# A change to a kernel

A Trainium2 kernel in raw Bass. Each change is traced through the code before it is run; then its result is given, and at the end why.

## The inputs

From the reference program:

~~~python
D_MODEL = 2048
BATCH = 1
SEQ = 256
DEPTH = 1
DEC_BATCH = 8
DEC_SEQ = 4
PAST_LEN = 2048
PAGE_SIZE = 128
MIX_A = D_MODEL // 2
MIX_B = D_MODEL - MIX_A
A_HEAD = 64
A_HEADS = MIX_A // A_HEAD
A_DECAY_RANK = 64
A_ICL_RANK = 64
A_GATE_RANK = 128
A_GN_EPS = A_HEAD * 1e-5
B_HEADS = 4
B_DV = MIX_B // B_HEADS
B_DQK = B_DV // 2
B_CONV = 4
B_CHUNK = 64
PEER_HEADS = 8
PEER_NKEYS = 128
PEER_NEXP = PEER_NKEYS * PEER_NKEYS
PEER_DKEY = 256
PEER_TOPK = 16
PEER_BLOCK = 128
NORM_EPS = 1e-6
A_SHIFT_COLS = 3 * MIX_A + A_DECAY_RANK + A_ICL_RANK + A_GATE_RANK
B_QK_COLS = 2 * B_HEADS * B_DQK
B_REST_COLS = 2 * MIX_B + 2 * B_HEADS
N_IN = A_SHIFT_COLS + B_QK_COLS + B_REST_COLS
A_SPLITS = (MIX_A, 2 * MIX_A, 3 * MIX_A, 3 * MIX_A + A_DECAY_RANK, 3 * MIX_A + A_DECAY_RANK + A_ICL_RANK)
B_SPLITS = (MIX_B, 2 * MIX_B, 2 * MIX_B + B_HEADS)
kernel_name = 'hybrid_rwkv7_mlstm_peer_step'
~~~

The reference program's inputs, by name, type and shape:

~~~text
x_prompt: float32 [1, 256, 2048]
x_sample: float32 [8, 4, 2048]
c_prompt: float32 [1, 2048]
c_sample: float32 [8, 2048]
state_rwkv_shift: float32 [1, 8, 3328]
state_rwkv_wkv: float32 [1, 8, 16, 64, 64]
state_mlstm_conv: float32 [1, 8, 3, 1024]
state_mlstm_C: float32 [1, 8, 4, 128, 256]
state_mlstm_n: float32 [1, 8, 4, 128]
state_mlstm_m: float32 [1, 8, 4]
w_ada: float32 [1, 2048, 12288]
b_ada: float32 [1, 12288]
norm_mix_g: float32 [1, 2048]
w_in: float32 [1, 2048, 6408]
a_mu: float32 [1, 3328]
a_w0: float32 [1, 1024]
a_w2: float32 [1, 64, 1024]
a_a0: float32 [1, 1024]
a_a2: float32 [1, 64, 1024]
a_g2: float32 [1, 128, 1024]
a_kk: float32 [1, 1024]
a_ka: float32 [1, 1024]
a_rk: float32 [1, 16, 64]
a_lnw: float32 [1, 1024]
a_lnb: float32 [1, 1024]
b_conv_w: float32 [1, 4, 1024]
b_conv_b: float32 [1, 1024]
b_ig_bias: float32 [1, 4]
b_fg_bias: float32 [1, 4]
b_norm_g: float32 [1, 1024]
w_out: float32 [1, 2048, 2048]
norm_ffn_g: float32 [1, 2048]
peer_wq: float32 [1, 2048, 2048]
peer_keys: float32 [1, 2, 8, 128, 128]
peer_u: float32 [1, 16384, 2048]
peer_v: float32 [1, 16384, 2048]
w_ada_final: float32 [2048, 4096]
b_ada_final: float32 [4096]
norm_final_g: float32 [2048]
~~~

## The kernel

This version passes the check below. Parts that the changes do not touch are left out, as marked.

~~~python
import math
from contextlib import ExitStack
import numpy as np
import concourse.bass as bass
from concourse import mybir
F32 = mybir.dt.float32
F32R = mybir.dt.float32r
U32 = mybir.dt.uint32
ALU = mybir.AluOpType
ACT = mybir.ActivationFunctionType
AX = mybir.AxisListType
P = 128
D = 2048
KT = D // P
TP, NB, TS = 256, 8, 4
SM = NB * TS
N = TP + SM
NS = NB + 1
# ... lines 19 to 21 left out
SHIFT = 3 * MIX + 256
AT = SHIFT // P
BH, DQK, DV = 4, 128, 256
# ... lines 25 to 29 left out
PH, NK, TOPK = 8, 128, 16
# ... lines 31 to 42 left out
PRM, PRM_N = columns([
# ... lines 44 to 49 left out
M_MODS = M_CST0 + CST0_N
# ... lines 51 to 62 left out
QUARTER = NK // 4
# ... lines 64 to 66 left out
M_ACTS = M_H2HI + KT * N
M_VACT = M_ACTS + 2 * QUARTER * N
M_PICKT = M_VACT + 8 * N
M_X1 = 45200
M_HOT = M_X1 + KT * N
GATE_TOKENS = 12
HOT_TOKENS = GATE_TOKENS // 3
# ... lines 74 to 76 left out
M_TMP = M_HOT + 3 * HOT_TOKENS * 2 * NK
# ... lines 78 to 132 left out
    def link(self, ins):
        self.n = self.n + 1
        ins.then_inc(self.sem, 1)
        self.eng.wait_ge(self.sem, self.n)
def build(nc, T):
    ctx = ExitStack()
    with ctx:
        kept = ctx.enter_context(nc.sbuf_tensor("kept", [P, M_BASE], F32))
        staged = ctx.enter_context(nc.sbuf_tensor("staged", [P, ARENA - M_BASE], F32))
        ps = [ctx.enter_context(nc.psum_tensor(f"bank{i}", [P, 512], F32)) for i in range(8)]
        sems = {}
        def S(name):
            if name not in sems:
                sems[name] = ctx.enter_context(nc.semaphore(name))
            return sems[name]
        def words(at, *dims, rows=P, first=0):
            mem, at = (kept, at) if at < M_BASE else (staged, at - M_BASE)
            v = mem[first:first + rows, at:at + math.prod(dims)]
            if len(dims) > 1:
                names = "abcd"[:len(dims)]
                v = v.rearrange(f"p ({' '.join(names)}) -> p {' '.join(names)}", **dict(zip(names[1:], dims[1:])))
            return v
# ... lines 155 to 158 left out
        def prm(name, i=None, n=1, rows=P, first=0):
            at, size = PRM[name]
            return words(M_PRM + at + (i or 0), n if i is not None else size, rows=rows, first=first)
        def aux(name, *dims, rows=P):
            return words(M_AUX + AUX[name][0], *(dims or (AUX[name][1],)), rows=rows)
        def over(v, axis, n):
            v = v.unsqueeze(axis)
            return v.broadcast_to([n if i == axis else d for i, d in enumerate(v.shape)])
        ident, ones, iota = cst0("ident"), cst0("ones"), cst0("iota")
        blk = cst1("blk")
        mods = words(M_MODS, 8, KT, NS)
        SH_A, SC_A, G_A, SH_C, SC_C, G_C, SH_F, SC_F = range(8)
# ... lines 171 to 300 left out
        best = words(M_VACT + 9 * PH * TOPK, 3, PH, TOPK)
# ... lines 302 to 308 left out
        xo = x1
        ysq = words(M_ACTS, KT, N)
        yn = words(M_ACTS + KT * N, KT, N)
        rms3 = words(M_ACTS + 2 * KT * N, 2, N)
        gain3 = words(M_ACTS + 2 * KT * N + 2 * N, KT, NS)
# ... lines 314 to 322 left out
        ring_lo = parts("ring_lo", M_RING, RING_SLOTS, D)
        hi_front = [parts("hi_front0", q5, D), parts("hi_front1", M_ADAS, D)]
        hi_peer = parts("hi_peer", M_HI2, 2, D)
        h_hi, h_lo = parts("h_hi", q5 + D, KT, N), parts("h_lo", M_H, KT, N)
        assert q5 + D + KT * N <= za
# ... lines 328 to 331 left out
        def samp(v):
            names = " ".join("xyz"[:len(v.shape) - 2])
            return v[..., TP:N].rearrange(f"p {names} (b t) -> p {names} b t", t=TS)
# ... lines 335 to 341 left out
        SEG = QUARTER
        segments = [("u", 0), ("u", 1), ("v", 0), ("u", 2), ("v", 1), ("u", 3), ("v", 2), ("v", 3)]
        n_end = n_p + len(segments) * SEG
# ... lines 345 to 350 left out
        def acts_split_n(n):
            s = (n - n_p) // SEG
            return SEG * sum(what == "v" for what, _ in segments[:s]) + (n - n_p) % SEG
        def hi_slot(n):
            return hi_front[n % 2] if n < n_ada1 else hi_peer[:, n % 2]
# ... lines 356 to 362 stand in the diff
        HI_ORDER = [0, 1, 2, 4] + [kt for b in range(3, KT - 3, 2) for kt in (b, b + 3)] + [13, 15]
        def xn_made(kt):
            return XN_ORDER.index(kt) + 1
        def h2_high(kt):
            at = HI_ORDER.index(kt)
# ... lines 368 to 371 left out
        def head_rows(f, n=8):
            return slice(64 + 32 * (f // 4), 64 + 32 * (f // 4) + n)
        PART = [slice(64 * e, 64 * e + 64) for e in range(2)]
        QUAD = [slice(32 * e, 32 * e + 32) for e in range(4)]
# ... lines 376 to 387 left out
        ada_order = [SC_A, SH_A, G_A, SH_C, SC_C, G_C, SH_F, SC_F]
# ... lines 389 to 399 left out
        def _(sp):
            def load(n, src, i=0, wait=True):
                if wait:
                    sp.wait_ge(used, i * RING_SLOTS + (n - RING_SLOTS + 1))
                sp.dma_start(ring[n % RING_SLOTS], src).then_inc(landed[n % RING_SLOTS], 16)
            def ada(j):
                part = ada_order[j]
                w, at = (T["w_ada"], part * D) if part < 6 else (T["w_adaf"], (part - 6) * D)
                for b in range(4):
                    for q in range(4):
                        n = ada_tile(j, b) + q
                        src = w[q * 512:(q + 1) * 512, at + b * 512:at + (b + 1) * 512]
                        if n >= RING_SLOTS:
                            sp.wait_ge(used, n - RING_SLOTS + 1)
                        sp.dma_start(ring[n % RING_SLOTS].rearrange("p (k c) -> p k c", k=4),
                                     src.rearrange("(k p) c -> p k c", p=P)).then_inc(landed[n % RING_SLOTS], 16)
            def tiles(n, src, count, at=0):
                with sp.Fori(0, count // RING_SLOTS) as i:
                    for j in range(RING_SLOTS):
                        load(n + j, src[bass.ds(i * RING_SLOTS + (at + j), 1)].rearrange("o p c -> (o p) c"), i)
            def load_gates(q, i, slot):
                sp.wait_ge(S("gates_applied"), i * 2 + (8 * (q - 1) + slot + 1))
                at = bass.ds(i * (2 * CHUNK * QUARTER) + slot * CHUNK * QUARTER, CHUNK * QUARTER)
                sp.dma_start(gates_in[slot], gates_dram[q - 1][:, at]).then_inc(S(f"gates_in{slot}"), 16)
            for j in range(2):
                ada(j)
            tiles(n_z, T["w_in"], 24, AT)
            tiles(n_z + 24, T["w_in"], 24)
            for j in range(2):
                load(n_z + 48 + j, T["w_in"][24 + j])
            for j in range(2, 8):
                ada(j)
            tiles(n_wo, T["w_out"], KT)
            tiles(n_q, T["w_q"], KT)
            v_dram = T["peer_v"].rearrange("(a b) d -> b a d", b=NK)
            for s, (what, q) in enumerate(segments):
                n0 = n_p + s * SEG
                if s == 3:
                    for slot in range(2):
                        sp.wait_ge(S(f"gates_stored{slot}"), 16 * (2 * GATE_BODIES + 1))
                if what == "u" and q < 2:
                    tiles(n0, T["peer_u"], SEG, q * QUARTER)
                elif what == "u":
                    with sp.Fori(0, SEG // 8) as i:
                        for j in range(8):
                            load(n0 + j, T["peer_u"][bass.ds(i * 8 + (q * QUARTER + j), 1)].rearrange("o p c -> (o p) c"),
# ... lines 446 to 448 left out
                else:
                    for half in range(2):
                        with sp.Fori(0, SEG // 16) as i:
                            for j in range(8):
                                n = n0 + half * SEG // 2 + j
                                src = v_dram[bass.ds(i * 16 + (q * QUARTER + 2 * j), 2), :,
                                             half * D // 2:(half + 1) * D // 2]
                                sp.wait_ge(used, i * 8 + (n - RING_SLOTS + 1))
                                sp.dma_start(ring[n % RING_SLOTS].rearrange("p (b d) -> p b d", b=2),
# ... lines 458 to 468 stand in the diff
                                ("hot_done", 3), ("gelu_done", 4), ("gates_copied", 3), ("gates_stored0", 16),
                                ("gates_stored1", 16), ("g_mul", 3), ("x1_squared", 1), ("gates_applied", 2)):
                pool.sem_inc(S(name), count)
            def store_c(h):
                pool.wait_ge(S("upd_used"), (h + 1) * NS)
                pool.dma_start(T["c_s"][h], cring[:, h % 2]).then_inc(S(f"c_stored{h % 2}"), 16)
                pool.dma_start(T["c_p"][h], c_out[:, h % 2]).then_inc(S(f"cp_stored{h % 2}"), 16)
            def lo(n, i=0):
                for c in range(2):
                    cols = slice(c * D // 2, (c + 1) * D // 2)
# ... lines 479 to 481 left out
            def lo_tiles(n, count):
                with pool.Fori(0, count // RING_SLOTS) as i:
# ... lines 484 to 489 left out
            for h in range(BH):
                if h >= 2:
                    pool.wait_ge(S(f"c_stored{h % 2}"), 16)
                pool.dma_start(cring[:, h % 2], T["c0"][h]).then_inc(S(f"c_landed{h % 2}"), 16)
                if h >= 1:
                    store_c(h - 1)
                if h == 1:
                    pool.dma_start(T["m_all"], mo).then_inc(S("small_stored"), 16)
                    pool.dma_start(T["conv_all"], cvo).then_inc(S("small_stored"), 16)
                    pool.dma_start(T["shift_all"], sho).then_inc(S("small_stored"), 16)
            store_c(BH - 1)
            pool.wait_ge(S("c_new"), BH)
            pool.dma_start(T["n_all"], n_out).then_inc(S("n_stored"), 16)
# ... lines 503 to 506 left out
            for p in range(PAIRS):
# ... lines 508 to 512 left out
                for i in range(LEVELS):
# ... lines 514 to 519 left out
                    if p == 0 and (i == 3 or i == 4):
                        half = slice(4 * (i - 3), 4 * (i - 3) + 4)
                        pool.wait_ge(S("ops_ready"), 4)
                        pool.tensor_tensor(k[:, half], r[:, half], k[:, half], ALU.mult).then_inc(S("rk_made"), 1)
                if p == 0:
                    pool.wait_ge(S("rk_made"), 2)
                    pool.tensor_tensor(k, k, over(prm("rk"), 2, N), ALU.mult).then_inc(S("rk_ready"), 1)
            pool.wait_ge(S("y_sum"), CH - 2)
            pool.dma_start(wkv_s, T["wkv0"]).then_inc(S("wkv_landed"), 16)
# ... lines 529 to 535 left out
            pool.dma_start(T["wkv_p"], state).then_inc(S("wkv_stored"), 16)
            pool.wait_ge(S("wkv_new"), MT)
            pool.dma_start(T["wkv_s"], wkv_s).then_inc(S("wkv_stored"), 16)
            pool.wait_ge(S("wkv_stored"), 32)
            pool.wait_ge(S("gated"), MT)
            pool.dma_start(x1, T["x"]).then_inc(S("reloaded"), 16)
            pool.dma_start(keys, T["keys"]).then_inc(S("reloaded"), 16)
# ... lines 543 to 548 left out
            for kt in H2_POOL:
                h2_kt = h2[:, kt, 0:TP]
                pool.wait_ge(S("xn_ready"), xn_made(kt))
                pool.tensor_scalar(h2_kt, h2_kt, mods[:, SH_C, kt, 0:1], None, ALU.add).then_inc(S("pool_shift"), 1)
                if kt > H2_POOL[0]:
                    pool_low(kt - 2)
            pool_low(H2_POOL[-1])
            for j in range(1, RING_SLOTS):
                lo(n_q + j)
# ... lines 558 to 563 stand in the diff
                return pe.matmul(out, lhsT, rhs, start=start, stop=stop)
            def turn(out, in_):
                return pe.transpose(out, in_, ident[0:in_.shape[0], 0:in_.shape[0]])
            def norm_sum(sq, first, bank, parts, step=0):
                for kt in range(parts):
                    if kt == 0 or step:
                        pe.wait_ge(S("squares"), first + kt * step)
                    mm = matmul(ps[bank][:, 0:N], ones, sq[:, kt, :], kt == 0, kt == parts - 1)
                mm.then_inc(S("square_sum"), 1)
# ... lines 573 to 663 left out
            pe.wait_ge(S("exp_done"), 2)
# ... lines 665 to 1025 left out
            pe.wait_ge(S("squares"), 1 + KT)
            matmul(ps[2][:, 0:N], ones, x1sq[:, 0, :], True, False)
            pe.wait_ge(S("x1_squared"), KT + 1)
            matmul(ps[2][:, 0:N], ones, x1sq[:, 1 + (KT - 1) % 2, :], False, True).then_inc(S("square_sum"), 1)
# ... lines 1030 to 1053 left out
            def u_segment(s, q):
                n0 = n_p + s * SEG
                def u_tile(i, j):
                    pe.wait_ge(S("gelu_done"), i * 4 + (q * SEG + j + 1))
                    if q >= 2:
                        pe.wait_ge(S("out_taken"), 16 * (q - 1) - 8 + j + 1)
                    dense(n0 + j, h2_hi, h2_lo, i, j)
                if q == 1:
# ... lines 1062 to 1068 left out
                    with pe.Fori(0, GATE_BODIES) as i:
                        for j in range(4):
                            pe.wait_ge(S("gelu_done"), i * 4 + (q * SEG + 4 + j + 1))
# ... lines 1072 to 1079 left out
            def v_tile(n, i, first, last, taken, gelus=None):
# ... lines 1081 to 1087 left out
                for dt, e in turns:
# ... lines 1089 to 1092 left out
                    if first and e == 0 and taken is not None:
                        pe.wait_ge(S("out_taken"), taken + (dt + 1))
                    cols = slice((e * 8 + dt) * P, (e * 8 + dt + 1) * P)
# ... lines 1096 to 1101 left out
            def v_segment(s, q):
                n0 = n_p + s * SEG
                for half in range(2):
                    n = n0 + half * SEG // 2
                    before = 16 * q + 8 * half - 8
                    for j in range(4):
                        v_tile(n + j, 0, j == 0, False, before if before >= 0 else None,
                               min(q + 2, 4) * SEG if j == half == 0 and s < 7 else None)
                    with pe.Fori(1, 3) as i:
# ... lines 1111 to 1113 left out
                        v_tile(n + j, 3, False, j == 3, None)
            for s, (what, q) in enumerate(segments):
                if what == "u":
                    u_segment(s, q)
                else:
# ... lines 1119 to 1125 stand in the diff
            eps = prm("eps", 0)
            def activate(out, in_, func, **kw):
                return act.activation(out, in_, func, **kw)
            def copy(out, in_):
                return act.activation(out, in_, ACT.Copy)
            def root(out, in_, scale, bias):
                return act.activation(out, in_, ACT.Sqrt, bias=bias, scale=scale)
# ... lines 1133 to 1150 stand in the diff
            def ada_store(j):
                act.wait_ge(S("ada_turned"), parts_turned(j))
                copy(mods[:, ada_order[j]].rearrange("p k s -> p (k s)"),
                     turn_bank(j)[:, 0:KT * NS]).then_inc(S("mods_raw"), 1)
            pending = [(j, q) for j in range(2, 8) for q in range(4)]
# ... lines 1156 to 1164 left out
            def hi(n, i=0):
# ... lines 1166 to 1168 left out
                for c in range(2):
                    cols = slice(c * D // 2, (c + 1) * D // 2)
                    copy(hi_slot(n)[:, cols], ring[n % RING_SLOTS][:, cols]).then_inc(S("hi_ready"), 1)
            def split_hi(src, dst, half, name):
                copy(dst[:, half * 8:(half + 1) * 8], src[:, half * 8:(half + 1) * 8]).then_inc(S("act_hi"), 1)
            act.dma_start(craw, T["c"]).then_inc(S("cond_in"), 16)
            act.dma_start(words(M_PRM, PRM_N), T["prm"]).then_inc(S("const_in"), 16)
            act.dma_start(words(M_CST0, CST0_N), T["cst0"]).then_inc(S("const_in"), 16)
            act.dma_start(words(M_CST1, CST1_N), T["cst1"]).then_inc(S("const_in"), 16)
            for half in range(2):
                act.dma_start(xT[:, half * 8:(half + 1) * 8], T["x"][:, half * 8:(half + 1) * 8]).then_inc(S("const_in"), 16)
            for name, src, dst in (("n0", T["n0"], aux("n0")), ("m0", T["m0"], aux("m0", rows=BH)),
                                   ("conv", T["conv0"], aux("conv")), ("shift", T["shift0"], aux("shift")),
                                   ("wg", T["w_g"], aux("wg")), ("w2", T["w2"], aux("w2")), ("a2", T["a2"], aux("a2")),
                                   ("g2", T["g2"], aux("g2"))):
                act.dma_start(dst, src).then_inc(S("aux_in"), 16)
            act.wait_ge(S("cond_in"), 16)
            activate(csig, craw, ACT.Sigmoid).then_inc(S("cond_sig"), 1)
            act.wait_ge(S("const_in"), 80)
            for kt in range(KT):
                ins = activate(xsq[:, kt, :], xT[:, kt, :], ACT.Square)
            ins.then_inc(S("squares"), 1)
# ... lines 1191 to 1195 left out
            for b in range(4):
# ... lines 1197 to 1201 left out
                kts = slice(4 * b, 4 * b + 4)
# ... lines 1203 to 1205 left out
                act.wait_ge(S("h_ready"), 2 * b + 1)
# ... lines 1207 to 1209 left out
                act.wait_ge(S("h_ready"), 2 * b + 2)
                copy(h_hi[:, kts, TP:N], hT[:, kts, TP:N]).then_inc(S("act_hi"), 1)
# ... lines 1212 to 1215 left out
            with act.Fori(0, 2) as i:
                for j in range(4):
# ... lines 1218 to 1221 left out
                    copy(zqs[:, j % 2, :, 3:7], ps[j % 2][:, TP:N].rearrange("p (b t) -> p b t", t=TS)).then_inc(S("z_free"), 1)
# ... lines 1223 to 1225 left out
                    activate(conv[:, 1, 0:TP + 56], conv[:, 0, 0:TP + 56], ACT.Sigmoid).then_inc(S("sig_ready"), 1)
# ... lines 1227 to 1237 left out
            act.wait_ge(S("exp_arg"), 1)
            chain.link(activate(row["t"], row["t"], ACT.Exp, scale=-1.0))
            activate(row["t"], row["t"], ACT.Ln, bias=ones[0:BH, 0:1]).then_inc(S("exp_done"), 1)
            act.wait_ge(S("exp_arg"), 2)
            activate(row["em"], row["m"], ACT.Exp, scale=-1.0)
            activate(row["ws"], row["ws"], ACT.Exp)
            activate(row["wi"][:, 0:SM], row["wi"][:, 0:SM], ACT.Exp).then_inc(S("exp_done"), 1)
            zxs = zx[:, :, TP + 1:ZXW].rearrange("p s (b t) -> p s b t", t=5)
            shift0 = aux("shift", AT, NB)
            def take_z(i, j, n):
# ... lines 1248 to 1252 left out
                copy(zxs[:, j % 2, :, 1:5], ps[j % 2][:, TP:N].rearrange("p (b t) -> p b t", t=TS)).then_inc(S("z_free"), 1)
# ... lines 1254 to 1262 left out
            activate(low[:, 1, :], low[:, 1, :], ACT.Sigmoid).then_inc(S("low_ready"), 1)
# ... lines 1264 to 1270 left out
            def decays(h):
                act.wait_ge(S("d_ready"), h + 1)
                activate(dd[:, 0, 0:TP + P], dd[:, 0, 0:TP + P], ACT.Exp, scale=-1.0)
                activate(dd[0:SM, 0, TP + P:DW], dd[0:SM, 0, TP + P:DW], ACT.Exp, scale=-1.0).then_inc(S("d_exp"), 1)
            decays(0)
            for h in range(BH):
                act.wait_ge(S("num_used"), h + 1)
                activate(hsq, hh, ACT.Square).then_inc(S("hsq_ready"), 1)
# ... lines 1279 to 1284 left out
                root(rec[:, 1, :], ps[5][:, 0:N], 1.0 / DV, eps).then_inc(S("ms_root"), 1)
# ... lines 1286 to 1290 left out
            for f in range(MT):
                for q, dst, bias in ((0, sig, "w0"), (1, B, "a0")):
                    act.wait_ge(S("low_sum"), 2 * f + q + 1)
                    activate(dst[:, f, :], ps[2 * q + f % 2][:, 0:N], ACT.Sigmoid, bias=prm(bias, f)).then_inc(S("low_used"), 1)
            act.wait_ge(S("kk_sum"), 1)
            root(headed, ps[4][64:128, 0:N], 1.0, prm("zero", 0, rows=64, first=64)).then_inc(S("kk_root"), 1)
# ... lines 1297 to 1304 left out
            activate(ar[:, :, 0, :], sig, ACT.Exp, scale=rate).then_inc(S("decays_ready"), 1)
            activate(ar[:, :, 1, :], lg, ACT.Exp, scale=rate).then_inc(S("decays_ready"), 1)
            act.wait_ge(S("k_new"), 1)
            activate(kd, lg, ACT.Exp, scale=-rate).then_inc(S("decays_ready"), 1)
# ... lines 1309 to 1378 left out
            for f in range(MT):
# ... lines 1380 to 1382 left out
                activate(tn[:, f % 2, :], ymix[:, f, :], ACT.Square).then_inc(S("ysq_ready"), 1)
                act.wait_ge(S("var_sum"), f + 1)
                root(hrt[:, f % 2, :], ps[f % 2][:, 0:N], 1.0 / AHD, prm("gneps", 0)).then_inc(S("var_root"), 1)
# ... lines 1386 to 1391 left out
            for half in range(2):
                split_hi(ymix, y_hi, half, "y")
            with act.Fori(0, KT // 4) as i:
                for j in range(4):
                    act.wait_ge(used, i * 4 + (n_wo + j + 1))
                    act.wait_ge(S("out_free"), i * 4 + (j + 3))
                    activate(x1sq[:, 1 + j % 2, :], x1[:, bass.ds(i * 4 + j, 1)].rearrange("p o n -> p (o n)"), ACT.Square
                             ).then_inc(S("x1_squared"), 1)
                    hi(n_wo + j + 2, i)
            norm_root(rms2, 2, 2)
            for at, kt in enumerate(HI_ORDER):
                if at == 2:
                    act.wait_ge(S("h_ready"), 9)
# ... lines 1405 to 1408 left out
                else:
                    act.wait_ge(S("xn_ready"), xn_made(kt))
                    activate(h2_hi[:, kt, 0:TP], h2[:, kt, 0:TP], ACT.Identity, bias=mods[:, SH_C, kt, 0:1]
                             ).then_inc(S("act_hi"), 1)
            with act.Fori(0, KT // 4) as i:
# ... lines 1414 to 1417 left out
            for b in range(3):
                w = P if b < 2 else SM
                act.wait_ge(S("scores"), b + 1)
                for q in range(4):
                    ins = copy(sc[0:w, b, 4 * q:4 * q + 4].rearrange("p g k -> p (g k)"), ps[4 * (b % 2) + q][0:w, :])
# ... lines 1423 to 1429 stand in the diff
                        hi(n0 + j + 2, i)
# ... lines 1431 to 1436 stand in the diff
                        act.wait_ge(S("g_mul"), i * 12 + (3 * j + e + 4))
                        copy(stage[j % 2][:, :, e * HOT_TOKENS:(e + 1) * HOT_TOKENS, :],
                             ps[4 + e][:, 0:HOT_TOKENS * NK].rearrange("p (t q k) -> p q t k", q=4, k=QUARTER)[:, 1:4]
                             ).then_inc(S("gates_copied"), 1)
# ... lines 1441 to 1445 left out
                if s == 1:
                    for j in range(4):
                        tile(0, j)
                    with act.Fori(0, GATE_BODIES) as i:
                        for j in range(4):
                            tile(i, 4 + j)
# ... lines 1452 to 1473 stand in the diff
            link = chain.link
            tt = dve.tensor_tensor
            stt = dve.scalar_tensor_tensor
            def ts(out, in_, s1, s2, op0, op1=None):
                if op1 is None:
                    return dve.tensor_scalar(out, in_, s1, None, op0)
                return dve.tensor_scalar(out, in_, s1, s2, op0, op1)
# ... lines 1481 to 1499 stand in the diff
                    dve.wait_ge(S("act_hi"), HI_BASE[name] + half + 1)
                    if name == "h":
                        dve.wait_ge(S("gates_ready"), half + 1)
                    tt(dst[:, kts], src[:, kts], hi[:, kts].bitcast(F32), ALU.subtract).then_inc(S("act_split"), 1)
# ... lines 1504 to 1506 left out
            dve.wait_ge(S("norm_root"), 1)
            link(dve.reciprocal(rms[:, 1, :], rms[:, 0, :]))
# ... lines 1509 to 1512 left out
            link(stt(out=gain, in0=mods[:, SC_A], scalar=1.0, in1=over(prm("gmix"), 2, NS), op0=ALU.add, op1=ALU.mult))
            for kt in range(KT):
                stt(out=hT[:, kt, 0:TP], in0=xT[:, kt, 0:TP], scalar=gain[:, kt, 0:1], in1=rms[:, 1, 0:TP],
                    op0=ALU.mult, op1=ALU.mult)
            hs = samp(hT)
            link(tt(hT[:, :, TP:N], xT[:, :, TP:N], over(rms[:, 1, TP:N], 1, KT), ALU.mult))
            link(tt(hs, hs, over(gain[:, :, 1:], 3, TS), ALU.mult))
            for b in range(4):
                kts = slice(4 * b, 4 * b + 4)
                m = mods[:, SH_A, kts]
                dve.wait_ge(S("mods_raw"), 2 + b)
                tt(m, m, over(prm("bada", SH_A * KT + 4 * b, 4), 2, NS), ALU.add).then_inc(S("h_ready"), 1)
                dve.wait_ge(S("h_ready"), 2 * b + 1)
                tt(hs[:, kts], hs[:, kts], over(mods[:, SH_A, kts, 1:], 3, TS), ALU.add).then_inc(S("h_ready"), 1)
                for kt in range(4 * b, 4 * b + 4):
                    dve.wait_ge(S("act_hi"), HI_BASE["h"] + 5 * b + kt % 4 + 1)
                    stt(out=h_lo[:, kt, 0:TP], in0=hT[:, kt, 0:TP], scalar=mods[:, SH_A, kt, 0:1],
                        in1=h_hi[:, kt, 0:TP].bitcast(F32), op0=ALU.add, op1=ALU.subtract).then_inc(S("act_split"), 1)
                dve.wait_ge(S("act_hi"), HI_BASE["h"] + 5 * b + 5)
                tt(h_lo[:, kts, TP:N], hT[:, kts, TP:N], h_hi[:, kts, TP:N].bitcast(F32), ALU.subtract
# ... lines 1533 to 1537 left out
            for is_k in range(2):
                scale = 1.0 if is_k == 0 else DQK ** -0.5
# ... lines 1540 to 1561 left out
            stt(out=row["t"], in0=row["f"], scalar=-1.0, in1=row["f"], op0=ALU.mult, op1=ALU.max).then_inc(S("exp_arg"), 1)
            dve.wait_ge(S("exp_done"), 1)
# ... lines 1564 to 1575 left out
            dve.tensor_copy(mo, row["m"][:, TP - 1:N:TS]).then_inc(S("exp_arg"), 1)
# ... lines 1577 to 1692 left out
            dve.reciprocal(headed, headed).then_inc(S("kk_inverse"), 1)
# ... lines 1694 to 1721 left out
            for p in range(PAIRS):
# ... lines 1723 to 1730 left out
                def add_bank(dst, q, bank):
                    tt(heads(dst, q), heads(dst, q), ps[bank][:, :].rearrange("p (h t) -> p h t", h=8),
                       ALU.add).then_inc(S("t_added"), 1)
                dve.wait_ge(S("eye_set"), p + 1)
                dve.wait_ge(S("masked_ready"), LEVELS * p + 1)
                for q in range(2):
                    tt(heads(Tt, q), heads(Tt, q), heads(mk[0], q), ALU.add).then_inc(S("t_added"), 1)
# ... lines 1738 to 1754 left out
                for fh in range(2):
                    fs = slice(4 * fh, 4 * fh + 4)
                    for j in range(2):
# ... lines 1758 to 1764 left out
                        tt(Mt[:, fs, j, :], src[:, :, L:2 * L], over(eye, 1, 4), ALU.add).then_inc(S("mr_done"), 1)
# ... lines 1766 to 1777 left out
            for e, dst in enumerate((Btok_s, vtok_s2)):
                dve.tensor_copy(dst.rearrange("p h x -> p (h x)"), ps[e][:, 256:512]).then_inc(S("tok_done"), 1)
# ... lines 1780 to 1798 left out
            for fi in range(2):
                dve.wait_ge(S("wkv_sum"), fi + 1)
                for g in range(4):
                    s_f = wkv_s[:, 2 * g + fi]
                    tt(s_f, s_f, ps[(0, 1, 4, 5)[g]][:, :].rearrange("p (b i) -> p b i", b=NB), ALU.add).then_inc(S("wkv_added"), 1)
                    dve.wait_ge(S("wkv_added"), 4 * fi + g + 1)
                    tt(s_f, s_f, over(cen_s[:, 2 * g + fi, :], 2, AHD), ALU.mult).then_inc(S("wkv_new"), 1)
            for f in range(MT):
                dve.wait_ge(S("mean_sum"), f + 1)
                stt(out=ymix[:, f, :], in0=ps[f % 4][:, 0:N], scalar=-1.0 / AHD, in1=ymix[:, f, :], op0=ALU.mult,
                    op1=ALU.add).then_inc(S("centred"), 1)
# ... lines 1810 to 1833 left out
            with dve.Fori(0, KT // 4) as i:
                chain.n = i * 4 + base
                for j in range(4):
                    dve.wait_ge(S("x1_squared"), i * 4 + (j + 1))
                    dve.wait_ge(S("squares"), i * 4 + (j + 1))
                    tt(sums, sums, x1sq[:, 1 + (j + 1) % 2], ALU.add).then_inc(S("squares"), 1)
# ... lines 1840 to 1849 left out
            dve.wait_ge(S("norm_root"), 2)
            link(dve.reciprocal(ps[3][:, 0:N], rms2[:, 0, :]))
            def h2_low(kt):
                dve.wait_ge(S("act_hi"), h2_high(kt))
                stt(out=h2_lo[:, kt, 0:TP], in0=h2[:, kt, 0:TP], scalar=mods[:, SH_C, kt, 0:1],
                    in1=h2_hi[:, kt, 0:TP].bitcast(F32), op0=ALU.add, op1=ALU.subtract).then_inc(S("act_split"), 1)
            def h2_row(kt):
                stt(out=h2[:, kt, 0:TP], in0=x1[:, kt, 0:TP], scalar=gain2[:, kt, 0:1], in1=ps[3][:, 0:TP],
                    op0=ALU.mult, op1=ALU.mult).then_inc(S("xn_ready"), 1)
            lows = list(H2_DVE)
            for at, kt in enumerate(XN_ORDER):
                h2_row(kt)
                if at == 1:
                    link(tt(h2[:, :, TP:N], h2[:, :, TP:N], over(ps[3][:, TP:N], 1, KT), ALU.mult))
                    tt(h2s, h2s, over(mods[:, SH_C, :, 1:], 3, TS), ALU.add).then_inc(S("h_ready"), 1)
# ... lines 1865 to 1913 left out
            dve.memset(best[2 * SM:P, 2], 0.0).then_inc(S("exp_arg"), 1)
            dve.wait_ge(S("exp_done"), 3)
# ... lines 1916 to 1928 left out
            def hot_rows(i, j, e):
                token = i * (4 * GATE_TOKENS) + (j * GATE_TOKENS + e * HOT_TOKENS)
                dve.wait_ge(S("hot_done"), i * 12 + (3 * j + e + 1))
                for t in range(HOT_TOKENS):
                    def at(row):
                        return pickT[:, row, bass.ds(token + t, 1)]
                    ts(hot1[:, e, t, :], ps[7][:, 0:NK], at(0), at(2), ALU.is_equal, ALU.mult)
# ... lines 1936 to 1952 left out
            def split_acts(n, q, at, i=0):
                dve.wait_ge(used, i * 4 + (n - 1))
                a = acts[q % 2][:, bass.ds(i * 8 + at, 2), :]
                dve.tensor_copy(act_hi[:, n % 2], a).then_inc(S("acts_hi"), 1)
                dve.wait_ge(S("acts_hi"), i * 4 + (acts_split_n(n) + 1))
                tt(act_lo[:, n % 2], a, act_hi[:, n % 2].bitcast(F32), ALU.subtract).then_inc(S("acts_split"), 1)
            def v_acts(s, q):
                n0 = n_p + s * SEG
                if s != 7:
                    split_acts(n0, q, 0)
                for half in range(2):
                    n1 = n0 + half * SEG // 2
                    if s == 6:
                        for j in range(1, 16):
                            split_acts(n1 + j, q, 2 * j)
                            if half == 0 and j == 1:
# ... lines 1969 to 1974 stand in the diff
                                split_acts(n1 + j, q, 2 * j, i)
                        for j in range(13, 16):
                            split_acts(n1 + j, q, 2 * j)
                    if half == 0:
                        split_acts(n1 + SEG // 2, q, 0)
                    elif s == 6:
                        dve.wait_ge(S("gates_applied"), 8 * 3 + 2)
                        split_acts(n0 + SEG, 3, 0)
                    for dt in range(8):
                        k_ = 16 * q + 8 * half + dt
                        if k_:
                            dve.wait_ge(S("out_taken"), k_)
                        if dt < 7:
                            dve.wait_ge(S("v_sum"), 7 * (2 * q + half) + dt + 1)
                        else:
                            dve.wait_ge(used, n1 + SEG // 2)
                        m = half * 8 + dt
                        gated_add(ps[dt], xo[:, m, :], mods[:, G_C, m, 0:1], mods[:, G_C, m, 1:NS]
                                  ).then_inc(S("out_taken"), 1)
            for s, (what, q) in enumerate(segments):
                if s == 1:
# ... lines 1996 to 1998 left out
                    dve.wait_ge(S("gelu_done"), SEG + 4)
                    with dve.Fori(0, GATE_BODIES - 1) as i:
# ... lines 2001 to 2007 left out
                elif what == "u" and q:
                    dve.wait_ge(S("gelu_done"), q * SEG + 4)
                    with dve.Fori(0, 4) as i:
                        for slot in range(2):
                            apply_gates(q - 1, i, slot)
                elif what == "v":
                    if q:
# ... lines 2015 to 2021 stand in the diff
}
def tiled(w):
    c = w.shape[1] // P
    return np.ascontiguousarray(w.reshape(KT, P, c, P).transpose(2, 1, 0, 3)).reshape(c, P, D)
# ... lines 2026 to 2028 left out
def kernel(x_prompt, x_sample, c_prompt, c_sample, state_rwkv_shift, state_rwkv_wkv, state_mlstm_conv,
# ... lines 2030 to 2038 left out
    prm = np.zeros((P, PRM_N), f)
    def vec(name, a):
        at, n = PRM[name]
        prm[:, at:at + n] = A(a).reshape(n, P).T
    for name, a in (("mu", a_mu), ("w0", a_w0), ("a0", a_a0), ("kk", a_kk), ("ka", a_ka), ("rk", a_rk), ("lnw", a_lnw),
                    ("lnb", a_lnb), ("convw", b_conv_w), ("convb", b_conv_b), ("bnorm", b_norm_g),
                    ("gmix", norm_mix_g), ("gffn", norm_ffn_g), ("gfin", norm_final_g)):
# ... lines 2046 to 2048 left out
    prm[0:BH, at] = A(b_ig_bias)[0]
    prm[32:32 + BH, at] = A(b_fg_bias)[0]
    prm[:, PRM["eps"][0]] = 1e-6
    prm[:, PRM["gneps"][0]] = AHD * 1e-5
# ... lines 2053 to 2060 left out
    x = np.concatenate([A(x_prompt)[0], A(x_sample).reshape(SM, D)])
    c = np.concatenate([A(c_prompt), A(c_sample)])
    u = A(peer_u)[0].reshape(NK, NK, KT, P)
    ins = {
        "x": by_tile(x), "c": by_tile(c), "prm": prm, "cst0": c0, "cst1": c1,
        "w_ada": A(w_ada)[0], "w_adaf": A(w_ada_final), "w_in": tiled(w_in0[:, 0:6400]), "w_g": w_g.reshape(P, -1),
        "w_out": tiled(A(w_out)[0]), "w_q": tiled(A(peer_wq)[0]),
        "peer_u": np.ascontiguousarray(u.transpose(1, 3, 2, 0)).reshape(NK, P, D), "peer_v": A(peer_v)[0],
        "keys": A(peer_keys)[0].transpose(3, 0, 1, 2).reshape(P, 2 * PH, NK),
# ... lines 2070 to 2078 left out
    arrays, T = {}, {}
    for name, a in ins.items():
        arrays[f"in_{name}"] = np.ascontiguousarray(a)
        T[name] = nc.dram_tensor(f"in_{name}", a.shape, F32, kind="ExternalInput").ap()
    for name, shape in OUTS.items():
        T[name] = nc.dram_tensor(f"out_{name}", shape, F32, kind="ExternalOutput").ap()
# ... lines 2085 to 2088 left out
    shift = o["shift_all"].transpose(2, 1, 0).reshape(NS, SHIFT)
# ... lines 2090 to 2098 left out
~~~

## The check

Each version is built for the chip and then run in the instruction-level simulator with its race detector on. The run must end, and the outputs must be finite and agree with the reference within bounds. A version can fail by a data race, a semaphore race, a deadlock, NaN or inf, wrong values, a read of memory that it has not written, or a refusal by the build. The simulator fills memory that was never written with NaN and refuses most reads of bytes that still belong to an earlier tile.

## Change 1, to the kernel above

~~~diff
--- before.py
+++ after.py
@@ -356,7 +356,7 @@
         SPLITS = {"h": (4, 5), "y": (8, 1), "h2": (8, 1)}
         HI_BASE = {"h": 1, "y": 21, "h2": 23}
         SPLIT_BASE = {"h": 1, "y": 21, "h2": 23}
-        NORM_BASE = {3: KT}
+        YN_POOL = [kt for kt in range(KT) if kt % 2 == 1]
         H2_POOL = list(range(3, KT, 2))
         H2_DVE = [kt for kt in range(KT) if kt not in H2_POOL]
         XN_ORDER = [0, 1, 3, 2] + [kt for b in range(5, KT, 2) for kt in (b, b - 1)]
@@ -458,11 +458,12 @@
                                              src.rearrange("b a d -> a b d")).then_inc(landed[n % RING_SLOTS], 16)
                                 if s == 6 and j % 4 == 3:
                                     load_gates(3, half * 2 + i, j // 4)
-            for half in range(2):
-                sp.wait_ge(S("y_done"), half + 1)
-                sp.wait_ge(S("y_done_act"), half + 1)
-                sp.dma_start(T["y"][:, half * 8:(half + 1) * 8], yn[:, half * 8:(half + 1) * 8]).then_inc(S("y_stored"), 16)
-            sp.wait_ge(S("y_stored"), 32)
+            sp.wait_ge(S("y_done"), 1)
+            for b in range(4):
+                sp.wait_ge(S("y_done_act"), 2 * b + 2)
+                sp.wait_ge(S("y_done_pool"), 2 * b + 2)
+                sp.dma_start(T["y"][:, 4 * b:4 * b + 4], yn[:, 4 * b:4 * b + 4]).then_inc(S("y_stored"), 16)
+            sp.wait_ge(S("y_stored"), 64)
         @block.gpsimd
         def _(pool):
             for name, count in (("z_free", 2), ("zq_free", 2), ("zx_free", 2), ("out_free", 2), ("q_free", 2),
@@ -558,6 +559,10 @@
             lo_tiles(n_q + RING_SLOTS, n_end - n_q - RING_SLOTS)
             for slot in range(2):
                 pool.wait_ge(S(f"c_stored{slot}"), 32)
+            for kt in YN_POOL:
+                pool.wait_ge(S("xn_ready"), KT + kt + 1)
+                pool.tensor_scalar(yn[:, kt, 0:TP], yn[:, kt, 0:TP], mods[:, SH_F, kt, 0:1], None, ALU.add
+                                   ).then_inc(S("y_done_pool"), 1)
         @block.tensor
         def _(pe):
             def matmul(out, lhsT, rhs, start=True, stop=True):
@@ -1119,7 +1124,12 @@
                     pe.wait_ge(S("gates_copied"), 12 * GATE_BODIES + 3)
                     v_segment(s, q)
             pe.wait_ge(S("out_taken"), 57)
-            norm_sum(ysq, 2 + KT, 0, KT, 1)
+            pe.wait_ge(S("y_half_sum"), 1)
+            matmul(ps[0][:, 0:N], ones, ysq[:, 0, :], True, False)
+            for kt in range(8, KT):
+                pe.wait_ge(S("squares"), 1 + KT + kt + 1)
+                mm = matmul(ps[0][:, 0:N], ones, ysq[:, kt, :], False, kt == KT - 1)
+            mm.then_inc(S("square_sum"), 1)
         @block.scalar
         def _(act):
             chain = Chain(act, S("act_step"))
@@ -1133,18 +1143,6 @@
             def norm_root(roots, c, bank):
                 act.wait_ge(S("square_sum"), c)
                 root(roots[:, 0, :], ps[bank][:, 0:N], 1.0 / D, eps).then_inc(S("norm_root"), 1)
-            def affine(dst, gains, shift, c, half, done):
-                act.wait_ge(S("xn_ready"), NORM_BASE[c] + half + 1)
-                for kt in range(half * 8 + 1, half * 8 + 8, 2):
-                    ins = activate(dst[:, kt, 0:TP], dst[:, kt, 0:TP], ACT.Identity, bias=mods[:, shift, kt, 0:1],
-                                   scale=gains[:, kt, 0:1])
-                ins.then_inc(done, 1)
-            def affine_split(dst, dst_hi, gains, shift, c, name):
-                for half in range(2):
-                    affine(dst, gains, shift, c, half, S("h_ready_act"))
-                    act.wait_ge(S("h_ready"), READY_BASE[c] + half + 1)
-                    act.wait_ge(S("h_ready_act"), NORM_BASE[c] + half + 1)
-                    split_hi(dst, dst_hi, half, name)
             def ada_take(j, quarter):
                 act.wait_ge(used, ada_tile(j, quarter) + 4)
                 copy(adas[:, quarter * P:(quarter + 1) * P], ada_bank(j, quarter)[:, 0:P]).then_inc(S("ada_copied"), 1)
@@ -1423,7 +1421,6 @@
                 ins.then_inc(S("score_copied"), 1)
             for s, (what, q) in enumerate(segments):
                 n0 = n_p + s * SEG
-                bodies = SEG // 4 - (s == 0 or s == len(segments) - 1)
                 def tile(i, j, ahead=True):
                     act.wait_ge(used, i * 4 + (n0 + j + 1))
                     if ahead:
@@ -1431,6 +1428,9 @@
                     if what == "u":
                         activate(acts[q % 2][:, bass.ds(i * 4 + j, 1), :].rearrange("p o n -> p (o n)"), ps[j % 4][:, 0:N],
                                  ACT.Gelu).then_inc(S("gelu_done"), 1)
+                def y_square(kt):
+                    act.wait_ge(S("out_taken"), 48 + kt + 1)
+                    activate(ysq[:, kt, :], xo[:, kt, :], ACT.Square).then_inc(S("squares"), 1)
                 def take_gates(i, j):
                     act.wait_ge(S(f"gates_stored{j % 2}"), i * 32 + 16 * (j // 2 + 1))
                     for e in range(3):
@@ -1452,22 +1452,39 @@
                             take_gates(i, j)
                     for j in range(4):
                         tile(1 + GATE_BODIES, j)
-                else:
-                    with act.Fori(0, bodies) as i:
+                elif s == 0:
+                    with act.Fori(0, SEG // 4 - 1) as i:
                         for j in range(4):
                             tile(i, j)
-                    if s == 0:
-                        act.wait_ge(S("exp_arg"), 3)
-                        activate(best, best, ACT.Exp).then_inc(S("exp_done"), 1)
-                    if bodies < SEG // 4:
+                    act.wait_ge(S("exp_arg"), 3)
+                    activate(best, best, ACT.Exp).then_inc(S("exp_done"), 1)
+                    for j in range(4):
+                        tile(SEG // 4 - 1, j)
+                elif s == 7:
+                    with act.Fori(0, 4) as i:
                         for j in range(4):
-                            tile(bodies, j, s == 0 or j < 2)
-            for kt in range(KT):
-                act.wait_ge(S("out_taken"), 48 + kt + 1)
-                activate(ysq[:, kt, :], xo[:, kt, :], ACT.Square).then_inc(S("squares"), 1)
+                            tile(i, j)
+                    for j in range(4):
+                        tile(4, j)
+                        for kt in (2 * j, 2 * j + 1):
+                            y_square(kt)
+                    with act.Fori(0, 2) as i:
+                        for j in range(4):
+                            tile(i, 20 + j)
+                    for j in range(4):
+                        tile(SEG // 4 - 1, j, j < 2)
+                else:
+                    with act.Fori(0, SEG // 4) as i:
+                        for j in range(4):
+                            tile(i, j)
+            root(words(M_TMP, 1), eps, 1.0 / D, eps)
+            for kt in range(8, KT):
+                y_square(kt)
             norm_root(rms3, 3, 0)
-            for half in range(2):
-                affine(yn, gain3, SH_F, 3, half, S("y_done_act"))
+            for kt in range(0, KT, 2):
+                act.wait_ge(S("xn_ready"), KT + kt + 1)
+                activate(yn[:, kt, 0:TP], yn[:, kt, 0:TP], ACT.Identity, bias=mods[:, SH_F, kt, 0:1]
+                         ).then_inc(S("y_done_act"), 1)
         @block.vector
         def _(dve):
             chain = Chain(dve, S("dve_step"))
@@ -1481,19 +1498,6 @@
             def add_bias(first, count):
                 m = mods[:, first:first + count].rearrange("p m k s -> p (m k) s")
                 link(tt(m, m, over(prm("bada", first * KT, count * KT), 2, NS), ALU.add))
-            def norm(src, dst, roots, gains, shift, scale, g, c, done):
-                link(stt(out=gains, in0=mods[:, scale], scalar=1.0, in1=over(prm(g), 2, NS), op0=ALU.add, op1=ALU.mult))
-                dve.wait_ge(S("norm_root"), c)
-                link(dve.reciprocal(roots[:, 1, :], roots[:, 0, :]))
-                for half in range(2):
-                    kts = slice(half * 8, (half + 1) * 8)
-                    tt(dst[:, kts], src[:, kts], over(roots[:, 1, :], 1, 8), ALU.mult).then_inc(S("xn_ready"), 1)
-                    dve.wait_ge(S("xn_ready"), NORM_BASE[c] + half + 1)
-                    for kt in range(half * 8, (half + 1) * 8, 2):
-                        ts(dst[:, kt, 0:TP], dst[:, kt, 0:TP], gains[:, kt, 0:1], mods[:, shift, kt, 0:1], ALU.mult, ALU.add)
-                    s_ = samp(dst[:, kts])
-                    link(tt(s_, s_, over(gains[:, kts, 1:], 3, TS), ALU.mult))
-                    tt(s_, s_, over(mods[:, shift, kts, 1:], 3, TS), ALU.add).then_inc(done, 1)
             def split_lo(src, hi, dst, name):
                 for half in range(2):
                     kts = slice(half * 8, (half + 1) * 8)
@@ -1969,6 +1973,15 @@
                                 dve.wait_ge(S("gelu_done"), 4 * SEG + 4)
                             if j % 4 == 3:
                                 apply_gates(3, 2 * half + j // 8, j // 4 % 2)
+                    elif s == 7 and half == 1:
+                        dve.wait_ge(S("squares"), 1 + KT + 8)
+                        for j in range(1, 16):
+                            split_acts(n1 + j, q, 2 * j)
+                            if 5 <= j < 12:
+                                ins = link(tt(ysq[:, 0], ysq[:, 0], ysq[:, j - 4], ALU.add))
+                        link(stt(out=gain3, in0=mods[:, SC_F], scalar=1.0, in1=over(prm("gfin"), 2, NS), op0=ALU.add,
+                                 op1=ALU.mult))
+                        dve.sem_inc(S("y_half_sum"), 1)
                     else:
                         with dve.Fori(0, 3) as i:
                             for j in range(1, 5):
@@ -2015,7 +2028,16 @@
                         dve.wait_ge(S("gates_applied"), 8 * q + 2)
                     v_acts(s, q)
             dve.wait_ge(S("out_taken"), 64)
-            norm(xo, yn, rms3, gain3, SH_F, SC_F, "gfin", 3, S("y_done"))
+            yns = samp(yn)
+            link(tt(yns, samp(xo), over(gain3[:, :, 1:], 3, TS), ALU.mult))
+            dve.wait_ge(S("norm_root"), 3)
+            link(dve.reciprocal(ps[3][:, 0:N], rms3[:, 0, :]))
+            for kt in range(KT):
+                stt(out=yn[:, kt, 0:TP], in0=xo[:, kt, 0:TP], scalar=gain3[:, kt, 0:1], in1=ps[3][:, 0:TP],
+                    op0=ALU.mult, op1=ALU.mult).then_inc(S("xn_ready"), 1)
+                if kt == 3:
+                    link(tt(yn[:, :, TP:N], yn[:, :, TP:N], over(ps[3][:, TP:N], 1, KT), ALU.mult))
+                    tt(yns, yns, over(mods[:, SH_F, :, 1:], 3, TS), ALU.add).then_inc(S("y_done"), 1)
 OUTS = {
     "y": (P, KT, N), "shift_all": (P, AT, NS), "wkv_p": (P, MT, AHD), "wkv_s": (P, MT, NB, AHD),
     "conv_all": (P, MT, NS, 3), "c_p": (BH, P, DV), "c_s": (BH, P, NB, DV), "n_all": (P, BH, NS), "m_all": (BH, NS),
~~~

### Trace

1. The diff, hunk by hunk.
 - Constants: `NORM_BASE` goes, `YN_POOL` (odd kt) arrives.
 - SP: y is stored in four blocks, waiting on `y_done`, `y_done_act`, `y_done_pool`; `y_stored` reaches 64.
 - Pool: adds SH_F to odd yn rows after `xn_ready` >= KT+kt+1.
 - PE: the last norm sum is one matmul of `ysq[:, 0]` after `y_half_sum`, then kt 8..15 into bank 0.
 - ACT: `affine` and `affine_split` go; `bodies` goes; `y_square` arrives; segment loops are split by s; in s == 7 eight squares sit between tiles 16..19; a dummy `root` and eight late squares follow; even yn rows get the shift.
 - DVE: `norm` goes; in s == 7, half 1, a wait on `squares`, the splits unrolled, seven adds into `ysq[:, 0]`, gain3, and `y_half_sum`.
 - DVE tail: reciprocal into bank 3, sixteen row products, sample columns.

2. Base value of `squares`. ACT increments once after the first squares. The DVE loop `tt(sums, sums, x1sq[...], ALU.add).then_inc(S("squares"), 1)` runs 4 × 4 = 16 times, after which PE waits for `1 + KT` = 17. The old final call `norm_sum(ysq, 2 + KT, 0, KT, 1)` waits for 18 on kt 0, so y squares start at 18. The new PE wait `1 + KT + kt + 1` gives 26 for kt 8 and 33 for kt 15. The DVE wait `1 + KT + 8` = 25 therefore means exactly that y_square(0) to y_square(7) have completed. The counts agree.

3. Base value of `xn_ready`. `h2_row` runs once per entry of `XN_ORDER`, 16 increments; the tail adds 16 more. Pool waits for 18, 20, ..., 32, ACT for 17, 19, ..., 31. Each means that row's product is complete. The counts close.

4. Does the ACT loop for s == 0 and the middle segments cover the same tiles? SEG = 128 // 4 = 32. For s == 0, seven bodies cover tiles 0..27, then the Exp, then `tile(7, j)` covers 28..31, all with ahead. The else branch does eight bodies. For s == 7: four bodies, 0..15; `tile(4, j)`, 16..19; `tile(i, 20 + j)` for i = 0, 1, 20..27; `tile(7, j, j < 2)`, 28..31. Coverage and the ahead flag match the removed code.

5. What does `used` mean? The loader reuses a slot after `used` >= n − RING_SLOTS + 1, so `used` >= m + 1 means PE has finished with tile m. DVE's `dve.wait_ge(used, n1 + SEG // 2)` before the last bank of a half agrees: tiles n1..n1+15 finished. ACT's `act.wait_ge(used, i * 4 + (n0 + j + 1))` thus waits for tile i*4+j of the segment to be finished by PE.

6. Can the first new squares start? y_square(0..7) wait for `out_taken` 49..56. In segment 7, half 0, DVE runs k_ = 48..55, each gated add bringing `out_taken` to 49..56. PE's tile 16 is the first of half 1, with before = 16*3 + 8 − 8 = 48, and it waits for up to 56. So when `tile(4, 0)` returns, all eight squares have their input. No block there.

7. Suspicion: does the DVE wait for 25 depend on tiles that DVE itself must feed? DVE program order in segment 7:
 - half 0: splits for tiles 1..15, then `split_acts(n1 + SEG // 2, q, 0)`, which is tile 16; then the eight gated adds.
 - half 1: `dve.wait_ge(S("squares"), 1 + KT + 8)` stands ahead of `for j in range(1, 16): split_acts(n1 + j, q, 2 * j)`. So tiles 17..31 are split only after 25.
 Here n1 = n0 + 16.

8. ACT program order in the same place:
 - `tile(4, 0)`: `used` >= n0 + 17, tile 16 finished. Tile 16 was split, so this is met. Its hi for tile 18 follows.
 - y_square(0), y_square(1): `squares` becomes 19.
 - `tile(4, 1)`: `used` >= n0 + 18, tile 17 finished by PE.
 - y_square(2), y_square(3) only after that; y_square(6) and (7) only after `tile(4, 3)`, `used` >= n0 + 20.
 DVE needs 25 and sees at most 19 until PE finishes tile 17.

9. Can PE finish tile 17 without its split? The tile's matmuls use `act_hi[:, n % 2]` and `act_lo[:, n % 2]`, made by `split_acts`, whose last op increments `acts_split`. The wait inside `v_tile` is in a left-out stretch. Still, tile 17's slot 1 held tile 15's values; the split signal `acts_split` is the count that marks a filled slot, and nothing else orders that DVE write before PE's read. With tile 17's split unissued, its count cannot be reached.

10. Could any other engine raise `squares`? The printed increments are the first ACT square, the DVE x1 loop and `y_square`. The late y_square(8..15) stand behind tile 31 on ACT. The prelude of `sem_inc` on Pool prints no `squares` entry in its visible part, and the base of 17 in step 2 leaves no spare six. The Trainium skill states ScalarE and VectorE queues are strict FIFO, so ACT cannot run y_square(2) past `tile(4, 1)`, nor DVE a split past its wait. The cycle is closed: DVE waits for ACT's squares, ACT for PE's tile 17, PE for DVE's split.

11. Remaining places, briefly. ysq lies at M_ACTS..+16N and yn at +16N..+32N. With the two act buffers 32N each, as M_VACT's offset suggests, that is the q = 2 buffer, spent by segment 6. rms3 and gain3 lie at 32N onward, in the q = 3 buffer; gain3 is written after split 31 on the same engine, behind linked adds, and rms3 later still. The reciprocal into ps[3] is fp32 on VectorE, a 4-byte PSUM write, which the skill's PSUM page allows, and follows `out_taken` >= 64. Pool touches only SBUF rows of yn and mods. SP's waits 2b+2 on both counters cover rows 4b..4b+3, and `y_done` covers the sample columns. None of these adds an earlier failure.

12. Forecast: the kernel should run through segment 7's first half and then stop, with `squares` at 19 and `used` at n0 + 17. The cycle does not depend on timing, so it is met on every schedule, before any of the new tail code executes. One unprinted link is PE's wait on the activation split, which tile 17 cannot do without.

Verdict before the run: it deadlocks (chance of passing: 4 in 100).

### Result

The version deadlocked.

~~~text
DeadlockException: Deadlock detected!
simulate(): machine quiescent with 41 timeline(s) still parked — deadlock:
  core 0 I-14278: parked on SemWait { wait: SyncWait { sync_type: semaphore, id: 230, ant_name: Some("acts_split"), wait_mode: sem_ge_imm, wait_value: Some(114), wait_reg: None }, receive_overhead_ns: 29 }
  core 0 I-1
~~~

## Trying a fix

Steps 7 to 10 found it. The `acts_split` wait of 114 is PE's for tile 17: 96 for three finished v segments, plus 18; the text is cut after it. One repair is to split tiles 17 to 19 before DVE waits on `squares`, yet wait before the first add.

~~~diff
--- before.py
+++ after.py
@@ -1975,7 +1975,8 @@
                                 apply_gates(3, 2 * half + j // 8, j // 4 % 2)
                     elif s == 7 and half == 1:
-                        dve.wait_ge(S("squares"), 1 + KT + 8)
                         for j in range(1, 16):
                             split_acts(n1 + j, q, 2 * j)
+                            if j == 4:
+                                dve.wait_ge(S("squares"), 1 + KT + 8)
                             if 5 <= j < 12:
                                 ins = link(tt(ysq[:, 0], ysq[:, 0], ysq[:, j - 4], ALU.add))
~~~

With j = 4 split first, PE can finish tile 19, so ACT passes `tile(4, 3)` and brings `squares` to 25 without further help from DVE. The adds begin at j = 5, still behind that wait, and no count changes. The remaining risk is the tail, which has not run: the new `root` writes a word at M_TMP whose other users are mostly unprinted, and could race with a DVE scratch there. Chance of passing: 82 in 100.

The patched version passed the check.

The run confirms that with the wait behind tile 20's split all waits are met and the outputs agree; a chip was not tried. The patch cures the fault and gives up no part of the change: the eight early squares, the seven adds and `y_half_sum` stay, though the splits of tiles 21 to 31 still wait for all eight squares. The forecast's race over `M_TMP` was a guess at left-out lines, and none was reported.

## Why change 1 failed

The rule: a wait may not stand, in its own engine's order, ahead of work that the awaited increments need. It follows from each engine's program order, with the Trainium skill's statement that the ScalarE and VectorE queues are strict FIFO. Before the change all y squares stood behind the last tile on ACT, and no DVE wait in the split loop named them. A chip would be harmed too: the same unsatisfiable waits hang it (not run).

The trace in hindsight. The cause was found before the run. Steps 7 and 8 decided it and hold. Step 9 rests on the left-out wait inside `v_tile`; the message settles it, since its count is that of tile 17's split. Its "slot 1" assumes an even tile base, which is not printed. Step 10's "no spare six" leans on the left-out lines raising no `squares`; the Pool list itself is printed whole, its first line in the diff, and has no such entry. The deadlock and the patched version's pass are consistent with it. The final `squares` and `used` values of step 12 are not in the message, though they follow from the code. Step 11's review of the new tail was first exercised by the patched version, which passed.

To carry over. When a wait is placed ahead of work on one engine, follow the awaited increments back through every engine that they depend on, and check that none needs work which stands behind that same wait.
